# A change to a kernel

A Trainium2 kernel in Tile. Each change is traced through the code before it is run; then its result is given, and at the end why.

## The inputs

From the reference program:

~~~python
D_MODEL = 1024
BATCH = 1
SEQ = 1024
DEPTH = 1
MEM_LEN = 256
MIX_W = 512
N_BRANCH = 3
S5_GROUP_CH = 16
S5_GROUPS = MIX_W // S5_GROUP_CH
S5_STATE = 64
GLA_HEADS = 4
GLA_DK = 64
GLA_DV = 128
GLA_GATE_RANK = 16
GLA_TAU = 16.0
GLA_CHUNK = 64
ATT_GROUPS = ((128, 1), (512, 4), (2048, 16))
ATT_HEADS_PER_GROUP = 4
N_ATT_HEADS = ATT_HEADS_PER_GROUP * len(ATT_GROUPS)
ATT_HEAD_DIM = MIX_W // ATT_HEADS_PER_GROUP
ATT_BLOCK = 128
ALIBI_MAX_EXP = 8.0
X_HEADS = 4
X_HEAD_DIM = D_MODEL // X_HEADS
D_FF = 4 * D_MODEL
RMS_EPS = 1e-6
PROJ_WIDTHS = (MIX_W,
               GLA_HEADS * GLA_DK,
               GLA_HEADS * GLA_DK,
               GLA_HEADS * GLA_DV,
               GLA_GATE_RANK,
               GLA_HEADS * GLA_DV,
               N_ATT_HEADS * ATT_HEAD_DIM,
               N_ATT_HEADS * ATT_HEAD_DIM,
               N_ATT_HEADS * ATT_HEAD_DIM,
               N_BRANCH * D_MODEL)
D_IN = sum(PROJ_WIDTHS)
~~~

The reference program's inputs, by name, type and shape:

~~~text
x: float32 [1, 1024, 1024]
mem: float32 [1, 256, 1024]
g_mix: float32 [1, 1024]
w_in: float32 [1, 1024, 9744]
s5_a_re: float32 [1, 32, 64]
s5_a_im: float32 [1, 32, 64]
s5_log_step: float32 [1, 32]
s5_b_re: float32 [1, 32, 64, 16]
s5_b_im: float32 [1, 32, 64, 16]
s5_c_re: float32 [1, 32, 16, 64]
s5_c_im: float32 [1, 32, 16, 64]
s5_d: float32 [1, 512]
w_glu: float32 [1, 512, 512]
b_glu: float32 [1, 512]
w_gla_gate: float32 [1, 16, 256]
b_gla_gate: float32 [1, 256]
g_gla_out: float32 [1, 128]
w_branch: float32 [1, 3, 512, 1024]
w_out: float32 [1, 1024, 1024]
g_mem: float32 [1024]
g_cross: float32 [1, 1024]
w_xq: float32 [1, 1024, 1024]
w_xkv: float32 [1, 1024, 2048]
w_xo: float32 [1, 1024, 1024]
g_mlp: float32 [1, 1024]
w_up: float32 [1, 1024, 4096]
w_down: float32 [1, 4096, 1024]
g_final: float32 [1024]
~~~

## The kernel

This version passes the check below. Parts that the changes do not touch are left out, as marked.

~~~python
import math
from contextlib import ExitStack
import numpy as np
import concourse.bass as bass
import concourse.tile as tile
from concourse import mybir
F32 = mybir.dt.float32
F32R = mybir.dt.float32r
U8 = mybir.dt.uint8
AF = mybir.ActivationFunctionType
ALU = mybir.AluOpType
AX = mybir.AxisListType
PSUM = bass.MemoryType.PSUM
DRAM = bass.MemoryType.DRAM
P = 128
D = 1024
SEQ = 1024
NT = SEQ // P
KD = D // P
# ... lines 20 to 26 left out
NCH = SEQ // L5
# ... lines 28 to 30 left out
GV_AT = 1
DEF2 = 4
LOOK = 3
A_S, A_2, A_K, B_K, M_K, H0_S, E_K = 2, 1, 6, 1, 4, 4, 7
OUT = (NT, P, KD, P)
NWAIT = 2
S5_SAVED = {"GTr": [4, 128], "GTi": [4, 128], "CLr": [576], "CLi": [576], "Tz": [8, 128], "ctab": [516], "stab": [516]}
# ... lines 38 to 44 stand in the diff
GLA_LV = (0, 2, 4, 6)
GLA_OUT = (0, 2, 4, 5, 7, 9)
GLA_O1 = 4
GLA_PER = 16
GATES_EARLY = [(1, j) for j in range(4)] + [(0, j) for j in range(4)] + [(2, 0)]
class Sides:
    def __init__(self):
        self.live = []
    def add(self, gen, rate):
        s = [gen, rate, 0.0]
        self.live.append(s)
        return s
    def tick(self, w=1.0):
        for s in list(self.live):
            s[2] += s[1] * w
            while s[2] >= 1.0 and s in self.live:
                s[2] -= 1.0
                self._step(s)
    def _step(self, s):
        try:
            next(s[0])
        except StopIteration:
            self.live.remove(s)
    def finish(self, s):
        while s in self.live:
            self._step(s)
def body(tc, I, out):
    nc = tc.nc
    PE, V, S, G, SP = nc.tensor, nc.vector, nc.scalar, nc.gpsimd, nc.sync
    es = ExitStack()
    uid = [0]
    def T(pool, shape, tag, dt=F32, bufs=None):
        uid[0] += 1
        return pool.tile(shape, dt, tag=tag, name=f"{tag}_{uid[0]}", bufs=bufs)
    def pool(name, **kw):
        return tc.tile_pool(name=name, bufs=1, **kw)
    def open_pool(name, **kw):
        cm = pool(name, **kw)
        p = cm.__enter__()
        return p, lambda: cm.__exit__(None, None, None)
    cst = es.enter_context(pool("cst"))
    wp = es.enter_context(pool("wp"))
    slot = es.enter_context(pool("slot"))
    ev = es.enter_context(pool("ev"))
    pm = es.enter_context(tc.tile_pool(name="pm", bufs=3, space=PSUM))
    pq = es.enter_context(tc.tile_pool(name="pq", bufs=5, space=PSUM))
    dr = es.enter_context(tc.tile_pool(name="dr", bufs=1, space=DRAM))
    es.enter_context(tc.manual_schedule())
    def mtile(shape):
        return T(pm, shape, "m")
    def qtile(shape):
        return T(pq, shape, "q")
    def tt(eng, o, a, b, op):
        return eng.tensor_tensor(out=o, in0=a, in1=b, op=op)
    def mul(o, a, b, eng=None):
        return tt(eng or V, o, a, b, ALU.mult)
    def add(o, a, b, eng=None):
        return tt(eng or V, o, a, b, ALU.add)
    def sub(o, a, b, eng=None):
        return tt(eng or V, o, a, b, ALU.subtract)
    def ts(o, a, s1, op0, s2=None, op1=None, eng=None):
        kw = {} if op1 is None else dict(op1=op1)
        return (eng or V).tensor_scalar(out=o, in0=a, scalar1=s1, scalar2=s2, op0=op0, **kw)
    def stt(o, a, s, b, op0, op1):
        return V.scalar_tensor_tensor(out=o, in0=a, scalar=s, in1=b, op0=op0, op1=op1)
    def act(o, a, f, **kw):
        return S.activation(o, a, f, **kw)
    def f(ap):
        return ap.bitcast(F32)
# ... lines 114 to 121 stand in the diff
        x = T(npool, [P, KD, P], "x", bufs=4)
        q.dma_start(x, I["x"][t])
        xs.append(x)
    p0_x(0, SP)
    gv = T(cst, [P, 5, KD], "gv")
    G.dma_start(gv, I["c_g"])
    ident = T(cst, [P, P], "ident")
    S.dma_start(ident, I["c_ident"])
    lmask = T(cst, [P, 7 * 64], "lmask", U8)
    mhalf = T(cst, [P, 16], "mhalf")
    V.memset(mhalf, -0.5)
# ... lines 133 to 138 stand in the diff
    V.memset(hsum, 0.0)
    V.memset(hsum[0:64, 0:1], 1.0)
    V.memset(hsum[64:128, 1:2], 1.0)
    def tr(o, a):
        n = a.shape[0]
        PE.transpose(o, a, ident[:n, :n])
    A_hi = T(slot, [P, KD * SEQ], "A_hi", F32R)
    A_lo = T(slot, [P, KD * SEQ], "A_lo", F32R)
    H = [a.rearrange("p (k n) -> p k n", k=KD) for a in (A_hi, A_lo)]
    H2 = [a.rearrange("p (h k n) -> p h k n", h=2, k=KD) for a in (A_hi, A_lo)]
    sides = Sides()
# ... lines 150 to 157 stand in the diff
    def win(c0, n=256):
        plan(kp(w_in[:, c0:c0 + n]), 0)
    for j in range(2):
        win(C_LR + 264 * j, 264)
    for c in (C_U, C_U + 256, C_GQ, C_GK):
        win(c)
    for i, (n, j) in enumerate(GATES_EARLY):
# ... lines 165 to 168 left out
    plan(kp(I["w_glu"]))
    plan(kp(I["w_branch"][0, :, 0:512]))
    plan(kp(I["w_branch"][1, :, 0:512]))
    for n in (0, 1):
        plan(kp(I["w_branch"][n, :, 512:1024]))
    for ip in range(2):
        for g in range(3):
            c = (4 * g + 2 * ip) * P
            plan([kp(w_in[:, x + c:x + c + P]) for x in (C_AQ, C_AK)], 0)
            win(C_AV + c)
            plan([kp(w_in[:, x + c + P:x + c + 2 * P]) for x in (C_AQ, C_AK)], 0)
    for j in (1, 2, 3):
        win(C_GT + 2 * D + 256 * j)
    for j in range(2):
        plan(kp(I["w_branch"][2, :, 512 * j:512 * (j + 1)]))
    for nm, nb, g in (("w_out", 4, None), ("w_xkv", 8, 1), ("w_xq", 4, 2), ("w_xo", 4, None)):
# ... lines 185 to 195 stand in the diff
            self.i = 0
            self.n_load = 0
# ... lines 198 to 203 stand in the diff
                self.load()
            self.begin(0)
        def load(self):
            i, half = divmod(self.n_load, 2)
# ... lines 208 to 227 stand in the diff
            n = k * c
            for q in range(4):
                self.todo.append((hi[:, q * n // 4:(q + 1) * n // 4], lo[:, q * n // 4:(q + 1) * n // 4], q, n // 4, gains[i], k // 4))
        def tick(self):
            if self.todo:
                hi, lo, q, n, g, nk = self.todo.pop(0)
                raw = self.raw[0][:, q % 2 * n:q % 2 * n + n]
                if g is None:
                    split(hi, lo, raw)
                else:
                    for k in range(nk):
                        c = slice(k * n // nk, (k + 1) * n // nk)
                        gk = gv[:, g, nk * q + k:nk * q + k + 1]
                        act(hi[:, c], raw[:, c], AF.Copy, scale=gk)
                        stt(lo[:, c], raw[:, c], gk, f(hi[:, c]), ALU.mult, ALU.subtract)
# ... lines 243 to 253 stand in the diff
            return [x[:, :k * c].rearrange("p (k c) -> p k c", k=k) for x in (hi, lo)]
    ws = Stream()
    clock = [0.0, 0]
    TICK = 1280.0
    late = []
    def defer(fn, n=1):
        late.append((clock[1] + n, fn))
    def flush():
        while late:
            late.pop(0)[1]()
    def spend(ns):
        clock[0] += ns
        while clock[0] >= TICK:
            clock[0] -= TICK
            clock[1] += 1
            while late and late[0][0] <= clock[1]:
                late.pop(0)[1]()
            if clock[1] % 2 == 0:
                ws.tick()
            sides.tick()
    def gemm(ps, lhs, rhs, K, first=True, last=True):
        for k in range(K):
# ... lines 276 to 278 left out
            for d in rh.shape[1:]:
                n *= d
            ns = max(107.0, n / 2.4)
            mm(ps, lh, rh, start=(first and k == 0), stop=False)
            mm(ps, lh, rl, start=False, stop=False)
            mm(ps, ll, rh, start=False, stop=(last and k == K - 1))
# ... lines 285 to 294 left out
        ps = qtile([P, 16])[:, :len(cols)]
# ... lines 296 to 307 left out
        ps = qtile([P, dg.shape[1]])
# ... lines 309 to 312 left out
        act(sq, x, AF.Square, scale=SCN)
        V.tensor_reduce(out=dst, in_=sq.rearrange("p k n -> p n k"), op=ALU.add, axis=AX.X)
# ... lines 315 to 349 left out
    def r_evac(j, t, ps):
        c0, n = (16, 248) if j == 0 else (0, 264)
        d0 = 0 if j == 0 else 248
# ... lines 353 to 366 left out
    def s5a(p, prm):
        N = 16
        def t_(n=N):
            return T(p, [P, n], f"s5t{uid[0]}")
        are, aim, lst, dD, i32, Br, Bi, Cr, Ci = prm
# ... lines 372 to 381 left out
        act(rho, er, AF.Exp, scale=8.0)
# ... lines 383 to 417 left out
        def cmul(dst, a, b, n):
            d, s1, s2 = slice(*dst), slice(*a), b
# ... lines 420 to 422 left out
            t1, t2 = tmp1[:, :, :n], tmp2[:, :, :n]
# ... lines 424 to 434 left out
        t1 = T(p, [P, N, 16], "wt1")
# ... lines 436 to 452 left out
        for _ in range(3):
# ... lines 454 to 565 left out
        for i, nm in enumerate(("s5_b_re", "s5_b_im", "s5_c_re", "s5_c_im")):
# ... lines 567 to 574 left out
        ps = (mtile if i is None or i % 2 else qtile)([P, 264])
# ... lines 576 to 596 left out
    def roots(pieces, got, need):
        for pi, (a, b) in enumerate(pieces):
# ... lines 599 to 614 left out
    HALVES = [(0, 512), (512, 1024)]
# ... lines 616 to 650 left out
    for _ in lload:
# ... lines 652 to 657 left out
        for _ in range(4 // (NT - NI)):
            ws.tick()
        p1_gemm(t, 1, None)
    def fm(w, evac, rhs, nf=2, nh=2, K=KD, width=512, mid=None):
        for h in range(nh):
            for fi in range(nf):
                if h == 1 and fi == 0 and mid is not None:
                    mid()
                ps = mtile([P, width])
                gemm(ps, both(lambda x, k: w[x][:, k, fi * P:(fi + 1) * P]), both(lambda x, k: rhs(x, k, h)), K)
                evac(fi, h, ps)
    def fmH(w, evac):
        fm(w, evac, lambda x, k, h: H[x][:, k, h * 512:(h + 1) * 512])
    def tm(w, evac, lhs, n=256, K=KD, nt=NT, pre=None):
# ... lines 672 to 677 left out
    def s5b(p, GH):
        got = [{} for _ in range(5)]
        def load(qd, names):
            if qd > 3:
                return
            for n in names:
                if n == "Ug":
                    got[qd][n] = t = T(p, [P, 8, P], n, bufs=2)
                    u = U_d[qd].rearrange("(g c) (s k) -> s c g k", c=16, s=L5)
                    for s in range(L5):
                        SP.dma_start(t[s * 16:(s + 1) * 16], u[s])
                    continue
                t = got[qd][n] = T(p, [P] + S5_SAVED[n], n, bufs=2 if n in ("ctab", "stab") else 1)
                G.dma_start(t, s5_d[n][qd])
# ... lines 692 to 694 left out
        for _ in range(2):
            yield
        for qd in range(4):
# ... lines 698 to 711 left out
            c1, s1 = ctab[:, :, 1:], stab[:, :, 1:]
# ... lines 713 to 731 left out
            c_, s_ = ctab[:, :, 1:NCH], stab[:, :, 1:NCH]
# ... lines 733 to 759 left out
            for q in range(2):
# ... lines 761 to 763 left out
                hi, lo = (g_.rearrange("p (c t) -> p t c", t=L5)[:, 4 * q:4 * q + 4, :] for g_ in gh)
# ... lines 765 to 808 left out
    def gla(p, B, GQ, GK, GV):
# ... lines 810 to 813 left out
        def tpair(tp, base):
            sl = slice(tp * 256, (tp + 1) * 256)
# ... lines 816 to 827 left out
            def e1():
                mul(s["Qe"], s["Qe"], q_)
                act(s["Ke"], s["Ke"], AF.Exp, scale=1.0 / 16)
            def e2():
# ... lines 832 to 834 left out
            def e3():
# ... lines 836 to 889 left out
            def outp(t, o0):
# ... lines 891 to 904 left out
                def ob():
# ... lines 906 to 911 left out
                    st = r["st"] = T(ev, [P, 8], "gst", bufs=2)
# ... lines 913 to 926 left out
                def of():
                    hi = T(ev, [P, 4, P], "e1", F32R, bufs=2)
                    lo = T(ev, [P, 4, P], "e2", F32R, bufs=2)
# ... lines 930 to 939 left out
        ev_list.sort(key=lambda e: (e[0], e[1]))
        now = 0
        for tick, _, fn in ev_list:
# ... lines 943 to 946 left out
    def u_evac(j):
        ub = T(gin, [P, 2, L5, NCH], "GK" if j else "GQ")
        def fn(fi, h, ps):
            ps, rb = (x.rearrange("p (c s) -> p s c", s=L5) for x in (ps, RSB[:, h * 512:(h + 1) * 512]))
            mul(ub[:, fi, :, h * 64:(h + 1) * 64], ps, rb)
            if h:
                SP.dma_start(U_d[2 * j + fi], ub[:, fi].rearrange("p s c -> p (s c)"))
        return fn
    sd_r = sides.add(roots(HALVES[1:], {"in": 9}, 0), 1.0)
    for j in range(2):
        fm(ws.next(), u_evac(j), lambda x, k, h: H[x][:, k, h * 512:(h + 1) * 512],
           mid=(lambda: sides.finish(sd_r)) if j == 0 else None)
    GQ = T(gin, [P, 2, SEQ], "GQ")
    GK = T(gin, [P, 2, SEQ], "GK")
    GV = T(gin, [P, NT, 512], "GV")
    GB = T(gin, [P, 2, SEQ], "B")
    fmH(ws.next(), lambda fi, h, ps: stt(GQ[:, fi, h * 512:(h + 1) * 512], ps, 0.125, RSB[:, h * 512:(h + 1) * 512], ALU.mult, ALU.mult))
    fmH(ws.next(), lambda fi, h, ps: mul(GK[:, fi, h * 512:(h + 1) * 512], ps, RSB[:, h * 512:(h + 1) * 512]))
    def gate_evac(n, j):
        def fn(fi, h, ps):
            o = T(ev, [P, 512], {1: "e1", 2: "e1", 3: "e2"}.get(2 * h + fi, "e3") if (n, j) == (2, 3) else "e3", bufs=2)
            mul(o, ps, RSB[:, h * 512:(h + 1) * 512])
            SP.dma_start(GT_d[n, 2 * j + fi, :, h * 512:(h + 1) * 512], o)
        return fn
    for n, j in GATES_EARLY[:GV_AT]:
        fmH(ws.next(), gate_evac(n, j))
    sides.finish(sd_s5a)
    close_s5a()
    gtp, close_gt = open_pool("gtmp", side="right")
    sd_gla = [sides.add(gla_prep(gtp, GB), RATE["gprep"])] + [sides.add(gla(gtp, GB, GQ, GK, GV), RATE["gla"])]
    for j in range(2):
        tm(ws.next(), lambda t, ps: ts(GV[:, t, 256 * j:256 * (j + 1)], ps, RSC[:, t:t + 1], ALU.mult), lambda x, k, t: H[x][:, k, t * P:(t + 1) * P])
    def p2():
        while any(x in sides.live for x in sd_gla):
            yield
        close_gt()
# ... lines 983 to 989 stand in the diff
        G.dma_start(bgl, I["b_glu"])
        close_s5()
    sd_p2 = sides.add(p2(), 1.0)
# ... lines 993 to 999 stand in the diff
        sl = slice(h * 512, (h + 1) * 512)
        sg = T(ev, [P, 512], "e1", bufs=2)
        act(sg, ps, AF.Sigmoid, bias=bgl[:, fi:fi + 1])
        y = T(ev, [P, 512], "e2", bufs=2)
        add(y, f(GH[0][:, fi, sl]), f(GH[1][:, fi, sl]))
        mul(y, y, sg)
        defer(lambda: split(YA[0][:, fi, sl], YA[1][:, fi, sl], y))
    fm(ws.next(), glu_evac, lambda x, k, h: GH[x][:, k, h * 512:(h + 1) * 512], nf=4, K=4)
    def yb_load():
        for k in range(4):
            for x in range(2):
                G.dma_start(GH[x][:, k, :], YB_d[x][:, k, :])
                yield
    sd_yb = sides.add(yb_load(), RATE["yb"])
    def branches(jobs, lgbuf):
        flush()
        seq = [(job, fi, h) for job in jobs for h in range(2) for fi in range(4)]
        lgs, ms = {}, {}
        def fetch(i):
            if i < len(seq):
                (n, j), fi, h = seq[i][0][:2], *seq[i][1:]
                lgs[i] = lgbuf(i)
                SP.dma_start(lgs[i], GT_d[n, 4 * j + fi, :, h * 512:(h + 1) * 512])
        def fetch_m(i):
            if i < len(seq) and seq[i][0][3] is not None:
# ... lines 1025 to 1028 left out
        for i, ((n, j, Y, src, dst, before), fi, h) in enumerate(seq):
# ... lines 1030 to 1066 left out
    def att(ip, g, h, q, k, v, O, st):
# ... lines 1068 to 1075 left out
        def stA(h, b):
            first = (b % sub_b) == 0
# ... lines 1078 to 1119 left out
        if h == 1:
            ps = qtile([32, P])
            tr(ps, st.rearrange("p h w b -> p (h w b)"))
            s2 = T(apool, [32, P], "s2", bufs=2)
# ... lines 1124 to 1126 left out
    def merge(ip, O):
        Lt = []
        for _ in range(MW):
            yield
        for g in range(3):
            d = DIL[g]
            L = T(opool, [16, 2, P], f"L{g}")
            src = ST_d[ip][g].rearrange("(h w b) n -> h w (b n)", h=2, w=2)
# ... lines 1135 to 1143 left out
        for _ in range(MW):
            yield
        N = [16, P]
        mn = T(opool, N, "mg0")
        nm = [T(opool, N, f"mga{g}") for g in range(3)]
# ... lines 1149 to 1173 left out
        for _ in range(MW):
# ... lines 1175 to 1185 left out
        for _ in range(MW):
            yield
        for u, (h, c) in enumerate(units):
# ... lines 1189 to 1191 left out
            sl = slice(c * 256, (c + 1) * 256)
# ... lines 1193 to 1205 left out
    def v_columns(v, d):
# ... lines 1207 to 1219 left out
        def evac(fi, h, ps):
            e = T(ev, [P, 512], "e3", bufs=2)
            rb = RSB[:, h * 512:(h + 1) * 512]
            mul(e.rearrange("p (r m) -> p r m", r=d), *(x.rearrange("p (m r) -> p r m", r=d) for x in (ps, rb)))
            defer(lambda: turn(fi, h, e), 2)
# ... lines 1225 to 1230 left out
    for ip in range(2):
        Os_prev, Os = Os, []
        for g in range(3):
            d = DIL[g]
            st = T(apool, [P, 2, 2, 8], "st", bufs=2)
            def qk_block(h):
# ... lines 1237 to 1241 left out
                def fn(fi, h, ps):
                    rb = RSB[:, h * 512:(h + 1) * 512]
                    if d == 1:
                        o, i_ = qk[:, fi, h * 512:(h + 1) * 512], ps
                    else:
                        m = 512 // d
                        o = qk[:, fi, :].rearrange("p (r m) -> p r m", r=d)[:, :, h * m:(h + 1) * m]
                        i_, rb = (x.rearrange("p (m r) -> p r m", r=d) for x in (ps, rb))
# ... lines 1250 to 1267 left out
            O = T(o0pool if g == 0 else opool, [P, 2, SEQ], f"O{g}", bufs=2 if g == 0 else 1)
# ... lines 1269 to 1280 left out
    def p4():
        while prev in sides.live:
# ... lines 1283 to 1291 left out
        YC = state["YC"] = [T(yp, [P, 4, SEQ], f"YC{x}", F32R) for x in range(2)]
        for h in range(2):
            for k in range(4):
                sl = slice(h * 512, (h + 1) * 512)
                split(YC[0][:, k, sl], YC[1][:, k, sl], O0s[k // 2][:, k % 2, sl])
# ... lines 1297 to 1299 left out
    sd_mg = sides.add(p4(), RATE["tail"])
    for j in (1, 2, 3):
        fmH(ws.next(), gate_evac(2, j))
    while "YC" not in state:
        sides._step(sd_mg)
    YC, X, close_y, close_x = (state[x] for x in ("YC", "X", "close_y", "close_x"))
    def m_src(j):
        def src(fi, h):
            m = T(ev, [P, 512], f"e{2 - fi % 2}", bufs=2)
            SP.dma_start(m, M1_d[4 * j + fi, :, h * 512:(h + 1) * 512])
            return m
        return src
    def dst2(j):
        def dst(fi, h, ps, lg, m):
            mul(lg, ps, lg)
            add(m, lg, m, eng=G)
            defer(lambda: split(H2[0][:, h, 4 * j + fi, :], H2[1][:, h, 4 * j + fi, :], m), DEF2)
        return dst
    def lg2(i):
        return RSB[:, i % 2 * 512:(i % 2 + 1) * 512] if i % 4 > 1 else T(ev, [P, 512], "e3", bufs=2)
    branches([(2, j, YC, m_src(j), dst2(j), None) for j in range(2)], lg2)
    sides.finish(sd_mg)
    sides.finish(state["sd_x"])
    flush()
    close_y()
    kvpool, close_kv = open_pool("kv")
# ... lines 1326 to 1331 stand in the diff
    RCM = T(mpool, [P, 2], "RCM")
    def mem_norm():
        for t in range(2):
            x = T(mpool, [P, KD, P], "x")
            G.dma_start(x, I["mem"][t])
            yield
            tile_sq(mpool, x, SSM[:, t * P:(t + 1) * P])
# ... lines 1339 to 1345 left out
        S.copy(RSM, spread(dg))
    sd_mem = sides.add(mem_norm(), 0.2)
    def tn(ap):
        return ap.rearrange("p (t n) -> p t n", n=P)
    def residual(a, b, d, ps):
        c = X[:, a // P:b // P, d, :]
        add(c, c, tn(ps))
# ... lines 1353 to 1359 stand in the diff
        for j in range(nb):
            w = ws.next()
            for pi, (a, b) in enumerate(pieces):
                for fi in range(2):
                    if j == 0 and ready is not None:
                        ready(pi, fi)
                    ps = mtile([P, b - a])
                    gemm(ps, both(lambda x, k: w[x][:, k, fi * P:(fi + 1) * P]), both(lambda x, k: rhs(x, k, pi)), KD)
                    residual(a, b, 2 * j + fi, ps)
                last(j - nb + 1, pi)
    def xsplit(got, need):
        for h in range(2):
            for d in range(KD):
                while got["in"] < need(h, d):
                    yield
                c = X[:, 4 * h:4 * h + 4, d, :]
                hi, lo = (tn(x[:, h, d, :]) for x in H2)
                split(hi, lo, c)
                yield
            got["out"] = h + 1
    got1 = {"in": 0, "out": 0}
    sd_n1 = [sides.add(roots(HALVES, got1, 1), RATE["roots"]), sides.add(xsplit(got1, lambda h, d: h + 1), RATE["norm1"])]
    def last_w_out(j, pi):
        if j == 0:
            got1["in"] = pi + 1
    res_gemm(4, HALVES, lambda x, k, pi: H2[x][:, pi, k, :], last_w_out)
    sides.finish(sd_mem)
    for j in range(4):
        fm(ws.next(), lambda fi, h, ps: mul(KT[j // 2][:, 2 * (j % 2) + fi, :], ps, RSM), lambda x, k, h: MT[x][:, k, :], nh=1, width=MEM)
    for j in range(4):
        tm(ws.next(), lambda t, ps: cps(VM[t][:, 256 * j:256 * (j + 1)], ps, RCM[:, t:t + 1]),
           lambda x, k, t: MT[x][:, k, t * P:(t + 1) * P], nt=2)
    close_m()
# ... lines 1393 to 1398 stand in the diff
    cross = {"done": 0}
    def cross_attention():
        units = [(p, h) for p in range(4) for h in range(4)]
        KS = [a[:, :8 * MEM].rearrange("p (k m) -> p k m", k=8) for a in (A_hi, A_lo)]
        VS = [a[:, 8 * MEM:16 * MEM].rearrange("p (t d) -> p t d", t=2) for a in (A_hi, A_lo)]
        qs, sc, pr_, pt_, po_ = {}, {}, {}, {}, {}
        prs = None
        def ksplit(h):
            split(*(x[:, 2 * h:2 * h + 2, :] for x in KS), KT[h // 2][:, 2 * (h % 2):2 * (h % 2) + 2, :])
        def vsplit(n):
            t, c = n % 2, slice(n // 2 * 512, n // 2 * 512 + 512)
            split(*(x[:, t, c] for x in VS), VM[t][:, c])
        def qsplit(u):
# ... lines 1412 to 1415 left out
            hi, lo = t[:, 0], t[:, 1]
            q = QX[p // 2][:, 2 * h:2 * h + 2, p % 2 * 256:(p % 2 + 1) * 256]
            S.copy(hi, q)
            sub(lo, q, f(hi), eng=G)
            qs[u] = (hi, lo)
        def cA(u):
            p, h = units[u]
            qh, ql = qs.pop(u)
            ps = qtile([P, 2, MEM])
            for t in range(2):
                for i in range(2):
                    a = slice(t * P, (t + 1) * P)
                    kh, kl = (x[:, 2 * h + i, :] for x in KS)
                    mm(ps[:, t, :], qh[:, i, a], kh, start=(i == 0), stop=False)
# ... lines 1430 to 1432 left out
        def cS(u):
            ps = sc[u]
            st = T(ev, [P, 4, 2], "cst", bufs=4)
# ... lines 1436 to 1438 left out
        def cE(u):
            ps, st = sc.pop(u)
# ... lines 1441 to 1444 left out
        def cS2(u):
            pr, st = pr_[u]
# ... lines 1447 to 1449 left out
        def cB(u):
            pr, _ = pr_.pop(u)
# ... lines 1452 to 1512 left out
    def begin_cross():
        cross["side"] = sides.add(cross_attention(), RATE["cross"])
    for j in range(4):
        fm(ws.next(), lambda fi, h, ps: mul(QX[h][:, 2 * j + fi, :], ps, RSB[:, h * 512:(h + 1) * 512]),
           lambda x, k, h: H2[x][:, h, k, :], mid=begin_cross if j == 3 else None)
    def ready(pi, fi):
# ... lines 1519 to 1549 stand in the diff
    def fin(a, b, ss, quick):
        n = (b - a) // P
        for _ in range(0 if quick else 3):
            yield
        r4 = T(ev, [P, 4], "rs4", bufs=3)[:, :n]
        root_a(r4, [[x[:, t:t + P] for x in ss] for t in range(0, b - a, P)])
        for _ in range(2):
# ... lines 1557 to 1559 left out
        ps = spread(dg)
        yield
        if quick:
            S.copy(RSB[:, b - P:b], ps[:, b - a - P:])
        for t in range(n):
            for q in range(0, KD, 4):
                c = X[:, a // P + t, q:q + 4, :]
                pool_ = quick and t == n - 1 and q == 4
                rs = RSB[:, b - P:b] if pool_ else ps[:, t * P:(t + 1) * P]
                mul(c, c, rs.unsqueeze(1).to_broadcast([P, 4, P]), eng=G if pool_ else V)
                store(a // P + t, q, 4, (SP, S)[q // 4] if quick else SP)
                yield
    def down(js, pieces, final):
        ac, w = [acts.pop(j) for j in js], [ws.next()]
        for a, b in pieces:
            group = 4 if len(js) > 1 and a == 0 else 1
            for d0 in range(0, KD, group):
                pss = [qtile([P, b - a]) for _ in range(group)]
                for i in range(len(js)):
                    for x in range(group):
                        d = d0 + x
                        gemm(pss[x], both(lambda x, k: w[i][x][:, k, d * P:(d + 1) * P]),
                             both(lambda x, k: ac[i][x][:, k, a:b]), 2, i == 0, i == len(js) - 1)
                        if i < len(w) < len(js):
                            w.append(ws.next(ahead=False))
                for x in range(group):
                    final(a, b, d0 + x, pss[x])
    def to_x(a, b, d, ps):
        c = X[:, a // P:b // P, d, :]
        add(c, c, tn(ps))
    def to_out(a, b, d, ps):
        c = X[:, a // P:b // P, d, :]
        add(c, c, tn(ps))
        q = RSB[:, a:b] if d == 0 else T(ev, [P, 512], "e3", bufs=2)[:, :b - a]
        act(tn(q), c, AF.Square, scale=SCN)
        if 0 < d < KD - 1:
            add(RSB[:, a:b], RSB[:, a:b], q, eng=G)
        act(c, c, AF.Copy, scale=gv[:, 4, d:d + 1])
        if d == KD - 2 and b == SEQ:
            for x in list(sides.live):
                sides.finish(x)
        if d == KD - 1:
            g = fin(a, b, [RSB[:, a:b], q], b == SEQ)
            if b < SEQ:
                sides.add(g, RATE["fin"])
# ... lines 1605 to 1619 stand in the diff
    i = np.arange(P)
    lm = np.zeros((P, 7, 64), np.float32)
    for li, h in enumerate(LEVELS):
        nb = 64 // h
        iq = (np.arange(nb)[:, None] * 2 * h + h + np.arange(h)[None, :]).reshape(-1)
        lm[:, li, :] = ((i[:, None] // (2 * h) == iq[None, :] // (2 * h)) & (i[:, None] % (2 * h) < h))
    slopes = (2.0 ** (-8.0 * np.arange(1, 13, dtype=np.float32) / 12)).astype(np.float32)
# ... lines 1627 to 1642 left out
def _layout(inp):
    a = {k: np.asarray(v) for k, v in inp.items()}
    sq = {k: (v[0] if v.shape[0] == 1 else v) for k, v in a.items()}
# ... lines 1646 to 1653 left out
    sq["b_glu"] = sq["b_glu"].reshape(4, 128).T
    sq["b_gla_gate"] = sq["b_gla_gate"].reshape(2, 128).T
    for k in ("x", "mem"):
        sq[k] = sq[k].reshape(-1, P, KD, P).transpose(0, 3, 2, 1)
    sq["c_g"] = np.stack([sq[k].reshape(KD, P).T for k in ("g_mix", "g_mem", "g_cross", "g_mlp", "g_final")], 1)
    sq.update(_consts())
    return {k: np.ascontiguousarray(v) for k, v in sq.items()}
# ... lines 1661 to 1667 stand in the diff
        args[name] = nc.dram_tensor(f"in_{name}_dram", a.shape, mybir.dt.from_np(a.dtype), kind="ExternalInput").ap()
    out = nc.dram_tensor("out_0_dram", OUT, F32, kind="ExternalOutput").ap()
    with tile.TileContext(nc) as tc:
        body(tc, args, out)
    r = _run(nc, [arrays], core_ids=[0])
    return np.ascontiguousarray(r.results[0]["out_0_dram"].transpose(0, 3, 2, 1)).reshape(1, SEQ, D)
~~~

## The check

Each version is built for the chip and then run in the instruction-level simulator with its race detector on. The run must end, and the outputs must be finite and agree with the reference within bounds. A version can fail by a data race, a semaphore race, a deadlock, NaN or inf, wrong values, a read of memory that it has not written, or a refusal by the build. The simulator fills memory that was never written with NaN and refuses most reads of bytes that still belong to an earlier tile. Tile gives a tile its slot at its first write; tiles of one tag take their slots in the order in which the code first writes them, while other ready work may be reordered; a deadlock over slots is found when the kernel is built.

## Change 1, to the kernel above

~~~diff
--- before.py
+++ after.py
@@ -38,7 +38,7 @@
 MAGIC = 12582912.0
 PI2 = (6.28125, 0.0019350051879882812, 2 * math.pi - 6.28125 - 0.0019350051879882812)
 PI_IN = float(np.nextafter(np.float32(math.pi), np.float32(0)))
-RATE = {"s5prep": 0.5, "s5a": 1.05, "gprep": 0.7, "gla": 1.0, "s5b": 1.0, "att": 0.75, "merge": 0.75, "tail": 1.8, "loadx": 0.1, "cross": 1.9, "cross2": 2.0, "norm1": 0.8, "norm2": 1.8, "roots": 1.0, "fin": 1.6, "yb": 0.8}
+RATE = {"s5prep": 0.5, "s5a": 1.05, "gprep": 0.7, "gla": 1.0, "s5b": 1.0, "att": 0.75, "merge": 0.75, "tail": 1.8, "loadx": 0.1, "cross": 1.9, "cross2": 2.0, "norm1": 0.8, "norm2": 1.8, "roots": 1.0, "fin": 1.6, "yb": 0.8, "combine": 0.6, "combine2": 1.6, "refill": 1.0}
 GLA_PRE = (0, 2, 4, 6, 8)
 GLA_L0 = 4
 GLA_SP = 2
@@ -114,8 +114,8 @@
     def split(hi, lo, src):
         S.copy(hi, src)
         sub(lo, src, f(hi))
-    def mm(o, l, r, start=True, stop=True):
-        PE.matmul(o, l, r, start=start, stop=stop)
+    def mm(o, l, r, start=True, stop=True, on_top=False):
+        PE.matmul(o, l, r, start=start, stop=stop, skip_group_check=on_top)
     npool, close_n = open_pool("n0", side="right")
     xs = []
     def p0_x(t, q):
@@ -133,6 +133,8 @@
     act(T(cst, [P, 16], "warm"), mhalf, AF.Sigmoid)
     RSB = T(cst, [P, SEQ], "RSB")
     RSC = T(cst, [P, 8], "RSC")
+    bgl = T(cst, [P, 8], "bgl")[:, 0:4]
+    T(ev, [P, 56], "pad")
     ones = T(cst, [P, P], "ones")
     V.memset(ones, 1.0)
     hsum = T(cst, [P, 2], "hsum")
@@ -150,8 +152,13 @@
     state = {}
     blocks, gains = [], []
     def plan(src, g=None):
-        blocks.append(src if isinstance(src, list) else [src])
+        src = src if isinstance(src, list) else [src]
+        k = src[0].shape[1] // 2
+        blocks.append([[x[:, i * k:(i + 1) * k, :] for x in src] for i in range(2)])
         gains.append(g)
+    def plan7(a, b):
+        blocks.append([[a], [b]])
+        gains.append("seven")
     def kp(ap):
         return ap.rearrange("(k p) c -> p k c", p=P)
     w_in = I["w_in"]
@@ -185,11 +192,16 @@
         for j in range(nb):
             plan(kp(I[nm][:, 256 * j:256 * (j + 1)]), g)
     NB = FF // 256
-    for j in range(NB + 1):
-        if j < NB:
-            plan(kp(I["w_up"][:, 256 * j:256 * (j + 1)]), 3)
-        if j:
-            plan(kp(I["w_down"][256 * (j - 1):256 * j, :]))
+    NC7 = 3
+    for j in range(NB):
+        w = kp(I["w_up"][:, 256 * j:256 * (j + 1)])
+        plan7(w[:, 0:4, :], w[:, 4:8, :])
+    for c in range(NC7):
+        for m in range(4):
+            w = I["w_down"][1024 * c:1024 * (c + 1), 256 * m:256 * (m + 1)].rearrange("(k x p) c -> x p k c", x=2, p=P)
+            plan7(w[0], w[1])
+    for j in range(4 * NC7, NB):
+        plan(kp(I["w_down"][256 * j:256 * (j + 1), :]))
     HB = 1056
     class Stream:
         def __init__(self):
@@ -198,6 +210,8 @@
             self.raw = []
             self.hl = {}
             self.todo = []
+            self.sums, self.n_hi, self.n_lo, self.done, self.started = {}, 0, 0, 0, False
+            self.queue7, self.parts, self.pair = [], {}, None
             for x in range(3):
                 if x == 2:
                     p0_x(1, SP)
@@ -208,20 +222,23 @@
             self.n_load += 1
             if i >= len(blocks):
                 return
-            src = blocks[i]
+            src = blocks[i][half]
             k, c = src[0].shape[1], sum(x.shape[2] for x in src)
             r = T(wp, [P, HB], "raw", bufs=3)
-            v = r[:, :k // 2 * c].rearrange("p (k c) -> p k c", k=k // 2)
+            v = r[:, :k * c].rearrange("p (k c) -> p k c", k=k)
             a = 0
             for x in src:
-                SP.dma_start(v[:, :, a:a + x.shape[2]], x[:, half * (k // 2):(half + 1) * (k // 2), :])
+                SP.dma_start(v[:, :, a:a + x.shape[2]], x)
                 a += x.shape[2]
             self.raw.append(r)
         def begin(self, i):
             if i >= len(blocks):
                 return
-            src = blocks[i]
-            k, c = src[0].shape[1], sum(x.shape[2] for x in src)
+            if gains[i] == "seven":
+                self.queue7 += [(i, n) for n in range(7)]
+                return
+            src = blocks[i][0]
+            k, c = 2 * src[0].shape[1], sum(x.shape[2] for x in src)
             hi = T(wp, [P, 2 * HB], "whi", F32R, bufs=2)
             lo = T(wp, [P, 2 * HB], "wlo", F32R, bufs=2)
             self.hl[i] = (hi, lo, k, c)
@@ -243,11 +260,75 @@
                 if q % 2:
                     self.raw.pop(0)
                     self.load()
+                return
+            if self.n_lo < len(self.queue7):
+                self.tick7()
+            elif self.queue7 and self.done >= self.n_lo - 4 and self.i < len(blocks) and gains[self.i] != "seven" and self.i not in self.hl:
+                self.begin(self.i)
+        def quarter(self, half, m):
+            return self.raw[half][:, :4 * 256].rearrange("p (k c) -> p k c", k=4)[:, :, m * P:(m + 1) * P]
+        def tick7(self):
+            if self.n_lo < self.n_hi:
+                n = self.n_lo
+                self.n_lo += 1
+                hi, lo, src = self.parts[n]
+                sub(lo, src, f(hi))
+                if n % 7 == 5:
+                    self.raw.pop(0)
+                    self.load()
+            n = self.n_hi
+            free = n // 4 == 0 or (self.started and self.done >= 4 * (n // 4 - 1))
+            if n < len(self.queue7) and free and (n % 7 in (0, 4, 5) or n in self.sums):
+                if n % 4 == 0:
+                    self.pair = [T(wp, [P, 2 * HB], nm, F32R, bufs=2) for nm in ("whi", "wlo")]
+                hi, lo = (x[:, n % 4 * 512:(n % 4 + 1) * 512].rearrange("p (k c) -> p k c", k=4) for x in self.pair)
+                src = {0: lambda: self.quarter(0, 0), 4: lambda: self.quarter(0, 0), 5: lambda: self.quarter(0, 1)}.get(n % 7, lambda: self.sums.pop(n))()
+                if n % 7 == 2:
+                    self.s2 = src
+                S.copy(hi, src)
+                self.parts[n] = (hi, lo, src)
+                self.n_hi += 1
+            n = self.n_hi
+            while n < len(self.queue7) and n % 7 in (0, 4, 5):
+                n += 1
+            if n >= len(self.queue7) or n in self.sums or n - self.n_hi > 1 or (n % 7 == 1 and self.n_lo < n - 1):
+                return
+            if n % 7 == 6:
+                out = self.s2
+            else:
+                out = T(ev, [P, 512], "e3", bufs=2).rearrange("p (k c) -> p k c", k=4)
+            if n % 7 == 1:
+                add(out, self.quarter(0, 1), self.quarter(1, 1), eng=G)
+                self.s1 = out
+            elif n % 7 == 2:
+                sub(out, self.s1, self.quarter(0, 0), eng=G)
+            elif n % 7 == 3:
+                sub(out, self.quarter(0, 0), self.quarter(0, 1), eng=G)
+                self.raw.pop(0)
+                self.load()
+            else:
+                sub(out, self.quarter(0, 0), out, eng=G)
+            self.sums[n] = out
+        def product(self):
+            self.started = True
+            if self.done % 7 == 0:
+                self.i += 1
+                if self.i < len(blocks) and gains[self.i] == "seven":
+                    self.begin(self.i)
+            while self.n_lo <= self.done:
+                before = (self.n_lo, self.n_hi, len(self.sums))
+                self.tick7()
+                assert before != (self.n_lo, self.n_hi, len(self.sums)), before
+            return self.parts.pop(self.done)[:2]
         def next(self, ahead=True):
             i = self.i
             self.i += 1
             while self.todo:
                 self.tick()
+            if i not in self.hl:
+                self.begin(i)
+                while self.todo:
+                    self.tick()
             if ahead:
                 self.begin(i + 1)
             hi, lo, k, c = self.hl.pop(i)
@@ -983,7 +1064,6 @@
         close_gin()
         ghp, state["close_gh"] = open_pool("gh")
         GH = state["GH"] = [T(ghp, [P, 4, SEQ], f"GH{x}", F32R) for x in range(2)]
-        bgl = state["bgl"] = T(ghp, [P, 4], "bgl")
         s5p, close_s5 = open_pool("s5b")
         sd_p2[1] = RATE["s5b"]
         yield from s5b(s5p, GH)
@@ -993,7 +1073,7 @@
     for n, j in GATES_EARLY[GV_AT:]:
         fmH(ws.next(), gate_evac(n, j))
     sides.finish(sd_p2)
-    GH, bgl = (state[x] for x in ("GH", "bgl"))
+    GH = state["GH"]
     ypool, close_y = open_pool("yy")
     YA = [T(ypool, [P, 4, SEQ], f"YA{x}", F32R) for x in range(2)]
     def glu_evac(fi, h, ps):
@@ -1326,6 +1406,7 @@
     KT = [T(kvpool, [P, 4, MEM], f"kv{x}") for x in range(2)]
     VM = [T(kvpool, [P, D], f"kv{2 + x}") for x in range(2)]
     mpool, close_m = open_pool("mem")
+    T(mpool, [P, 8], "pad")
     MT = [T(mpool, [P, KD, MEM], f"MT{x}", F32R) for x in range(2)]
     SSM = T(mpool, [P, MEM], "SSM")
     RSM = T(mpool, [P, MEM], "RSM")
@@ -1353,7 +1434,7 @@
         if d == 0:
             act(tn(RSB[:, a:b]), c, AF.Square, scale=SCN)
             return
-        q = T(ev, [P, 512], "e3", bufs=2)[:, :b - a]
+        q = T(ev, [P, 512], "e2", bufs=2)[:, :b - a]
         act(tn(q), c, AF.Square, scale=SCN)
         add(RSB[:, a:b], RSB[:, a:b], q, eng=G)
     def res_gemm(nb, pieces, rhs, last, ready=None):
@@ -1393,6 +1474,7 @@
     for x in sd_n1:
         sides.finish(x)
     cpool, close_c = open_pool("crs")
+    T(cpool, [P, 8], "pad")
     QX = [T(cpool, [P, 8, 512], f"qx{x}") for x in range(2)]
     OX = []
     SC = 1.0 / 16
@@ -1519,31 +1601,220 @@
         cross["side"][1] = RATE["cross2"]
         while cross["done"] < (2, 3, 4)[pi]:
             sides._step(cross["side"])
-    got2 = {"in": 0, "out": 0}
+    ORD = (1, 5, 6, 7, 2, 4, 3)
+    mis, close_mis = open_pool("mis", side="right")
+    ng = T(cst, [P, 4], "ng")
+    ts(ng, gv[:, 3, 0:4], -1.0, ALU.mult)
+    BQ = {i: [a[:, n * 2048:(n + 1) * 2048] for a in (A_hi, A_lo)] for n, i in enumerate(ORD[:4])}
+    def bq(i, k):
+        return [x[:, k * 512:(k + 1) * 512] for x in BQ[i]]
+    def msb(tag="fm"):
+        return T(mis, [P, 512], "fm", bufs=6) if tag == "fm" else T(ev, [P, 512], tag, bufs=2)
+    got2 = {"in": 0, "j": 0, "free": False, "end": False}
     sd_n2 = []
+    filled = {}
+    def combine():
+        def gk(k):
+            return gv[:, 3, k:k + 1]
+        def x(h, d):
+            return X[:, 4 * h:4 * h + 4, d, :]
+        def gsplit(i, k, src, g):
+            hi, lo = (tn(y) for y in bq(i, k))
+            act(hi, src, AF.Copy, scale=g)
+            stt(lo, src, g, f(hi), ALU.mult, ALU.subtract)
+        while got2["j"] < 2:
+            yield
+        t1 = []
+        for k in range(4):
+            gsplit(1, k, x(0, k), gk(k))
+            y = msb("e1")
+            act(tn(y), x(1, k), AF.Copy, scale=gk(k))
+            t1.append(msb())
+            stt(tn(t1[k]), x(0, k), ng[:, k:k + 1], tn(y), ALU.mult, ALU.add)
+            yield
+            split(*bq(5, k), t1[k])
+            yield
+        for ks, ready in (((0, 1), "free"), ((2, 3), "end")):
+            while not got2[ready]:
+                yield
+            for k in ks:
+                z = msb("e2")
+                stt(tn(z), x(1, k + 4), gk(k + 4), tn(t1[k]), ALU.mult, ALU.subtract)
+                split(*bq(6, k), z)
+                stt(tn(t1[k]), x(0, k + 4), gk(k + 4), tn(z), ALU.mult, ALU.subtract)
+                yield
+            for k in ks:
+                y = msb("e1")
+                act(tn(y), x(1, k), AF.Copy, scale=gk(k))
+                stt(tn(y), x(1, k + 4), gk(k + 4), tn(y), ALU.mult, ALU.subtract)
+                split(*bq(7, k), y)
+                yield
+        filled[6] = filled[7] = True
+        for k in range(4):
+            gsplit(2, k, x(0, k + 4), gk(k + 4))
+            yield
+        filled[2] = True
+        for k in range(4):
+            hi, lo = bq(4, k)
+            S.copy(hi, t1[k])
+            sub(lo, t1[k], f(hi), eng=G)
+            yield
+        filled[4] = True
+        for k in range(4):
+            y = msb()
+            hi, lo = bq(3, k)
+            act(tn(y), x(1, k + 4), AF.Copy, scale=gk(k + 4))
+            S.copy(hi, y)
+            sub(lo, y, f(hi), eng=G)
+            yield
+        filled[3] = True
+    sd_c = sides.add(combine(), RATE["combine"])
     def last_xo(j, pi):
         if j == -1 and pi == 2:
-            sd_n2.append(sides.add(xsplit(got2, lambda h, d: (0 if d < 6 else 1, 1 if d < 6 else 3)[h]), RATE["norm2"]))
             sd_n2.append(sides.add(roots(THIRDS, got2, 1), RATE["roots"]))
+        if pi == 2:
+            got2["j"] = j + 4
         if j == 0:
             got2["in"] = pi + 1
+            got2["free"] = True
     res_gemm(4, THIRDS, lambda x, k, pi: OX[pi - 1][:, x, k, :] if pi else H2[x][:, 1, k, :], last_xo, ready)
     close_c()
+    close_kv()
     fpool, close_f = open_pool("ffn")
-    while got2["out"] < 1:
-        sides._step(sd_n2[0])
+    for n, i in enumerate(ORD[4:]):
+        BQ[i] = [T(fpool, [P, 2048], f"b{n}{x}", F32R) for x in range(2)]
+    got2["end"] = True
+    sd_c[1] = RATE["combine2"]
+    ACT_d = T(dr, [NC7, 7, 4, P, 512], "ACT_d")
+    ACR_d = T(dr, [NB - 4 * NC7, 2, 2, P, 512], "ACR_d")
+    fills, loads = [], []
+    def refill():
+        while len(loads) < 5 and len(loads) < len(fills):
+            r = msb()
+            SP.dma_start(r, fills[len(loads)][2])
+            loads.append(r)
+        if not fills or fills[0][0] > ws.done:
+            return False
+        _, key, _, (hi, lo) = fills.pop(0)
+        r = loads.pop(0)
+        S.copy(hi, r)
+        sub(lo, r, f(hi), eng=G if filled.get("n", 0) % 3 == 2 else V)
+        filled["n"] = filled.get("n", 0) + 1
+        if not fills or fills[0][1] != key:
+            filled[key] = True
+        return True
+    def refilling():
+        while True:
+            refill()
+            yield
+    def need(key):
+        while not filled.get(key):
+            if key in (2, 3, 4, 6, 7) and sd_c in sides.live:
+                sides._step(sd_c)
+            else:
+                assert refill(), key
+    def seven(key, on):
+        def prod(i, ps, first, mid=None):
+            need(key(i))
+            hi, lo = ws.product()
+            for k in range(4):
+                bh, bl = bq(i, k)
+                mm(ps, hi[:, k, :], bh, start=(first and k == 0), stop=False, on_top=not first)
+                mm(ps, hi[:, k, :], bl, start=False, stop=False, on_top=not first)
+                mm(ps, lo[:, k, :], bh, start=False, stop=(k == 3), on_top=not first)
+                if k == 1 and mid is not None:
+                    mid()
+                if k < 3:
+                    spend(3 * 512 / 2.4)
+            clock[0] += 3 * 512 / 2.4
+            ws.done += 1
+        a = mtile([P, 512])
+        prod(1, a, True)
+        d = qtile([P, 512])
+        prod(5, d, True)
+        b = mtile([P, 512])
+        prod(6, b, True)
+        u, v = msb("e1"), msb("e1")
+        S.copy(u, b)
+        def with_u():
+            add(u, u, a)
+            on[0](u)
+        c = qtile([P, 512])
+        prod(7, c, True, with_u)
+        add(v, u, c)
+        on[1](v, d)
+        prod(2, a, False)
+        on[2](a)
+        prod(4, c, False)
+        on[3](u, c)
+        prod(3, d, False)
+        on[4](u, v, d)
+    filled[1] = filled[5] = True
+    R0, R1 = RSB[:, 0:512], RSB[:, 512:1024]
+    def up(j):
+        c, n = divmod(j, 4)
+        whole = c == NC7
+        st = {}
+        def put(i, src):
+            if whole:
+                return
+            SP.dma_start(ACT_d[c, i - 1, n], src)
+        def put2(fi, h, src):
+            if whole:
+                SP.dma_start(ACR_d[n, fi, h], src)
+        def relu2(o, src, rb):
+            stt(o, src, 0.0, rb, ALU.max, ALU.mult)
+            act(o, o, AF.Square)
+        def on_v(v, d):
+            if j == 0:
+                for x in sd_n2:
+                    sides.finish(x)
+            add(v, v, d)
+            relu2(v, v, R1)
+            put(3, v)
+            put2(1, 1, v)
+        def on_11(a):
+            st["r"] = r = msb("e2")
+            relu2(r, a, R0)
+            put(1, r)
+            put2(0, 0, r)
+        def on_21(u, c_):
+            st["w"] = w = msb("e2")
+            add(w, c_, u)
+            relu2(w, w, R0)
+            put(2, w)
+            put2(1, 0, w)
+        def on_12(u, v, d):
+            add(u, u, d)
+            relu2(u, u, R1)
+            put2(0, 1, u)
+            if whole:
+                return
+            def sums():
+                r, w = st["r"], st["w"]
+                t1, t2, t4 = msb(), msb(), msb()
+                sub(t1, u, r, eng=G)
+                sub(t2, v, t1, eng=G)
+                sub(u, v, u, eng=G)
+                sub(t4, w, t2, eng=G)
+                for i, t in ((5, t1), (6, t2), (7, u), (4, t4)):
+                    put(i, t)
+            defer(sums)
+        seven(lambda i: i, (lambda u: None, on_v, on_11, on_21, on_12))
+    def down7(c, m):
+        d0, d1 = 2 * m, 2 * m + 1
+        def x(h, d):
+            return X[:, 4 * h:4 * h + 4, d, :]
+        def to(h, d, t, eng=None):
+            add(x(h, d), x(h, d), tn(t), eng=eng)
+        def on_u(u):
+            to(1, d0, u, G)
+            to(0, d1, u, G)
+        def on_v(v, d):
+            to(1, d1, d)
+            to(1, d1, v, G)
+        seven(lambda i: (c, i), (on_u, on_v, lambda a: to(0, d0, a), lambda u, c_: to(0, d1, c_), lambda u, v, d: to(1, d0, d)))
     acts = {}
-    def up(j):
-        a = [T(fpool, [P, 2, SEQ], f"ac{x}", F32R, bufs=2) for x in range(2)]
-        def evac(fi, h, ps):
-            r = T(ev, [P, 512], "e2", bufs=2)
-            stt(r, ps, 0.0, RSB[:, h * 512:(h + 1) * 512], ALU.max, ALU.mult)
-            act(r, r, AF.Square)
-            sl = slice(h * 512, (h + 1) * 512)
-            defer(lambda: split(a[0][:, fi, sl], a[1][:, fi, sl], r))
-        fm(ws.next(), evac, lambda x, k, h: H2[x][:, h, k, :],
-           mid=(lambda: [sides.finish(x) for x in sd_n2]) if j == 0 else None)
-        acts[j] = a
     def store(t, q, n, eng):
         k = slice(q, q + n)
         eng.dma_start(out[t][:, k, :], X[:, t, k, :])
@@ -1605,15 +1876,41 @@
                 return
             for _ in g:
                 pass
-    up(0)
-    for j in range(NB - 1):
-        up(j + 1)
-        flush()
-        if j < NB - 2:
-            down([j], HALVES, to_x)
+    def refills(block, tail):
+        n0 = 7 * block
+        c = (block - NB + 1) // 4
+        if not tail:
+            for p_, i in enumerate(ORD):
+                for k in range(4):
+                    fills.append((n0 + p_ + 1, (c, i), ACT_d[c, i - 1, k], bq(i, k)))
+            return
+        for n in range(NB - 4 * NC7):
+            acts[4 * NC7 + n] = a = [x.rearrange("p (f n) -> p f n", f=2) for x in BQ[ORD[n]]]
+            for fi in range(2):
+                for h in range(2):
+                    fills.append((n0 + n + 1, ("tail", n), ACR_d[n, fi, h], [x[:, fi, h * 512:(h + 1) * 512] for x in a]))
+    sd_f = None
+    for j in range(NB):
+        if j == NB - 1:
+            flush()
+            refills(j, False)
+            sd_f = sides.add(refilling(), RATE["refill"])
+        up(j)
+    flush()
+    for c in range(NC7):
+        for m in range(4):
+            if m == 3:
+                refills(NB + 4 * c + 3, c == NC7 - 1)
+            down7(c, m)
+    for j in range(4 * NC7, NB - 2):
+        need(("tail", j - 4 * NC7))
+        down([j], HALVES, to_x)
+    for j in range(NB - 2, NB):
+        need(("tail", j - 4 * NC7))
+    sides.live.remove(sd_f)
     down([NB - 2, NB - 1], THIRDS, to_out)
     close_f()
-    close_kv()
+    close_mis()
     close_x()
     es.close()
 def _consts():
@@ -1661,7 +1958,7 @@
 def kernel(**inputs):
     import concourse.bacc as _bacc
     from concourse.bass_utils import run_bass_kernel_spmd as _run
-    nc = _bacc.Bacc("TRN2", target_bir_lowering=False, num_devices=1)
+    nc = _bacc.Bacc("TRN2", target_bir_lowering=False, num_devices=1, dynamic_dma_scratch_size=4096)
     arrays, args = {}, {}
     for name, a in _layout(inputs).items():
         arrays[f"in_{name}_dram"] = a
~~~

### Trace

1. The diff in order.
 - `RATE` gains three keys, and `mm` gains `on_top` → `skip_group_check`.
 - `bgl` moves to `cst`. Unwritten `pad` tiles enter `ev`, `mem` and `crs`.
 - `plan` stores two K halves; `plan7` and gain "seven" are new. The w_up/w_down order changes.
 - `Stream` gets `tick7`, `product` and a late `begin`. It uses tags `raw`(3), `whi`/`wlo`(2) and `e3`(2).
 - `residual` moves from `e3` to `e2`.
 - The MLP becomes seven-product multiplication: `combine`, `refill`, `seven`, `up`, `down7`, pool `mis` (`fm` ×6), DRAM `ACT_d`/`ACR_d`, operands `BQ` in A_hi/A_lo and `fpool`.
 - `close_kv` moves earlier, and the DMA scratch becomes 4096.

2. Is the algebra right? Write W blocks as A11=quarter(0,0), A21=quarter(0,1), A12 and A22 from the second half.
 - n%7=1: A21+A22=S1. 2: S1−A11=S2. 3: A11−A21=S3, then `raw.pop(0)`. 4: A12. 5: A22. 6: `sub(out, self.quarter(0, 0), out)` = A12−S2=S4.
 - `ORD` = 1,5,6,7,2,4,3 pairs these with B11, T1, T2, T3, B21, T4, B22.
 - `combine` forms t1=B12−B11, z=B22−t1, y=B22−B12, and t1:=B21−z, which is −T4.
 - In `seven`, u=P6+P1, v=u+P7, v+P5=C22, a=P1+P2=C11, u+(P7−P4)=C21 and u+(P5+P3)=C12. With T4 negated every sign fits.

3. Do the down operands match? `up(j)` makes features 256j+128fi. The w_down rearrange "(k x p)" puts row 256k+128x+p in half x, chunk k, so k=n and x=fi.
 - `put` sends r to 1, w to 2, v to 3, w−t2 to 4, u−r to 5, v−t1 to 6, v−u to 7.
 - `down7` adds u to C12 and C21, d=P5 and v to C22, then a, c and d. Each output receives its full sum.

4. Does `tick7` reuse e3 too early? Trips from zero:
 - T1: hi0, S1 (slot A). T2: lo0, hi1, S2 (slot B). T3: lo1, hi2, then S3 in A, after lo1, the last S1 reader.
 - T4: lo2, hi3; n runs to 6, difference 2, so return. T5: lo3, hi4, S4 in place in B, after lo2. T6: lo4, hi5. T7: lo5, pop, hi6; S1' is refused because n_lo=6<7. T8: lo6, hi7, S1'.
 - lo precedes hi within each tick, so n_lo=n_hi before every hi, and no reader trails its overwriter. `raw` pops likewise follow all five readers of each half. Other e3 writers are absent here: `residual` now uses e2, and `to_out` comes after the last sum.

5. Can `whi` be overwritten under a product? Group g needs `done >= 4 * (g - 1)`, so groups up to g−2 are already issued.
 - Group 1 needs `started`, hence the last w_xo GEMM is issued.
 - 28 blocks ×7 = 196 = 49 groups. At n_lo=196 and done≥192 the elif begins the first plain block in group 47's slot. `i` was advanced at done=189 to that block. Otherwise `next` begins it.
 - The `product` assertion: each stalled state either makes a sum or moves hi, since done=n implies `free`. Closed.

6. Is bq(1)/bq(5) written before `filled[1] = filled[5] = True` is trusted? `combine` starts when got2["j"]≥2, after w_xo block 1.
 - Two more blocks remain. Per block: 2·(5120+2560+2560)=20480 ns, 16 ticks of 1280. 32 ticks at 0.6 give about 19 steps; the first loop needs 8. It is issued well before `up(0)`, assuming the omitted GEMM lines spend that time.
 - d=0..3 are complete by then, and KS/VS in columns 0–4095 are finished because `ready` steps cross attention to done=4 at block 0.

7. bq(6)/(7) lie in columns 4096–8191, which w_xo piece 0 reads as H2[:,1]. `free` is set after piece 0 of the last block, so its reads are issued first; k=0,1 need d=4,5, done in block 2. k=2,3 wait for `end`. `need` steps `combine` for 2,3,4,6,7.

8. e1: u and v occupy both slots during `seven`. `combine` takes e1 only before `filled[6]`, which `need(6)` forces before u is first written. After that it takes only y tiles from `fm`, beside the four t1 taken before, and t1 are last read in the bq(4) loop. `sums` is deferred one tick and runs inside the next prod(1), before the next u. Closed.

9. PSUM accumulation: a gets start=True in product 1, is read by VectorE in `with_u`, then receives product 2 with start=False. The Trainium skill's PSUM page says VectorE reads and writes leave has_written alone, and an unstarted matmul adds where the bit is set. Each tile owns a full bank (3+5=8), so no other `first_mm` clears it. c and d behave the same; Tile orders each read before the next matmul. VectorE operands include at most one PSUM tensor each, and GpSimd operands (raw, u, v, X, t1 among them) are all SBUF.

10. Refill: gate n0+p+1 for block 15 is 105+p+1, so bq(i) is overwritten only after that block's last read of it. `refills(NB + 4c + 3)` gives c+1 and n0=7·block. At down7(0,0), done=112 clears gate 106. Loads hold at most 5 of 6 `fm` slots, and whole-block `up` makes no sums. Tail gates 190–193 are below 196. `sd_f` is removed before `to_out` finishes the sides, so the endless generator causes no hang.

11. Space at w_xo, bytes: slot 65536, wp 12672+2·16896=46464, kv 16384, crs 32768+32=32800, X 32768, e1–e3 12288, fm 12288: 218528. The printed cst tiles add about 6000 and small ev tiles about 500, giving about 225000. The limit is a little below 229376−4096=225280. OX and the remaining cst, ev and cross tiles are in omitted lines, so the total cannot be closed. Later, `fpool` is 6·8192=49152, no more than kv+crs, so no later peak arises. The shrunken scratch matches a deliberately fitted budget; whether 4096 suffices for the GpSimd descriptors is not shown.

12. Pools: crs, kv close in stack order before `ffn`; `mis` on the right closes before X. `bgl` is loaded by `G.dma_start(bgl, I["b_glu"])` before glu. The pads are never read. `q` tiles: d and c are live with at most a few root tiles among five.

13. Forecast: no fault follows from the printed lines. The riskiest new access is the read of bq(1)/bq(5) behind an unconditional flag, closed by the 32-tick count in step 6. The leftover doubt is the tight space and reduced scratch, which would be a refusal. A pass is expected.

Verdict before the run: it passes the check (chance of passing: 77 in 100).

### Result

The version passed the check. It also gave the right result on a Trainium2 chip.

## Why change 1 passed

A near version deadlocked:

~~~text
DeadlockException: Deadlock detected!
Tile raw_2127_14196 (needed by I-14197, InstDMACopy from kernel.py::231) is waiting for a slot of tag 'raw' of pool 'wp' (bufs=3); all of that tag's slots are held by raw_2085_13831, raw_2090_13876, raw_2112_14069.
Tile whi_2116_14111 (needed by I-14113, InstTensorCopy from kernel.py::288) is waiting for a slot of tag 'whi' of pool 'wp' (bufs=2); all of that tag's slots are held by whi_2080_13800, whi_2105_14027.
If the tiles on a line above must be live at the same time, raise bufs= for their tag or give some of them another tag.
  line 1967, in kernel: with tile.TileContext(nc) as tc:
~~~

From that version to this one:

~~~diff
--- before.py
+++ after.py
@@ -115,6 +115,6 @@
         S.copy(hi, src)
         sub(lo, src, f(hi))
-    def mm(o, l, r, start=True, stop=True):
-        PE.matmul(o, l, r, start=start, stop=stop)
+    def mm(o, l, r, start=True, stop=True, on_top=False):
+        PE.matmul(o, l, r, start=start, stop=stop, skip_group_check=on_top)
     npool, close_n = open_pool("n0", side="right")
     xs = []
@@ -278,5 +278,5 @@
                     self.load()
             n = self.n_hi
-            free = n // 4 == 0 or (n // 4 == 1 and self.started) or self.done >= 4 * (n // 4 - 1)
+            free = n // 4 == 0 or (self.started and self.done >= 4 * (n // 4 - 1))
             if n < len(self.queue7) and free and (n % 7 in (0, 4, 5) or n in self.sums):
                 if n % 4 == 0:
@@ -1720,7 +1720,7 @@
             for k in range(4):
                 bh, bl = bq(i, k)
-                mm(ps, hi[:, k, :], bh, start=(first and k == 0), stop=False)
-                mm(ps, hi[:, k, :], bl, start=False, stop=False)
-                mm(ps, lo[:, k, :], bh, start=False, stop=(k == 3))
+                mm(ps, hi[:, k, :], bh, start=(first and k == 0), stop=False, on_top=not first)
+                mm(ps, hi[:, k, :], bl, start=False, stop=False, on_top=not first)
+                mm(ps, lo[:, k, :], bh, start=False, stop=(k == 3), on_top=not first)
                 if k == 1 and mid is not None:
                     mid()
~~~

The place most easily broken is group 1's first write into `whi`. Group 0 takes one of the tag's two slots while the last w_xo block still holds the other, and that block's matmuls read it until its GEMM ends.

The line that protects it is `free = n // 4 == 0 or (self.started and self.done >= 4 * (n // 4 - 1))`. `started` is set only in `product`, which is first called from `up(0)`, after `res_gemm`.

The near version had `(n // 4 == 1 and self.started) or self.done >= 4 * (n // 4 - 1)`. For n // 4 == 1 the last clause is `done >= 0`, always true, so `started` guarded nothing.

The fifth tick of the last block's roughly eight therefore issued `S.copy(hi, src)` for n=4. Counting down that hunk puts this copy at the message's kernel.py::288: whi_2116_14111 waits while two `whi` tiles hold both slots, likely the last w_xo block's and group 0's. The waiting copy on ScalarE, and the queued `sub(lo, src, f(hi))` on VectorE, then likely hold back work behind them that the remaining w_xo matmuls need; the message names no waiting PSUM tile, so which work that is is not shown. The `raw` wait follows, likely from the later pop and load.

The deciding rule, that a tile waits for a slot whose release depends on later instructions, comes from the code and the message.

The trace in hindsight. Step 5 decided it: group 1 "needs `started`, hence the last w_xo GEMM is issued".

Step 4 is false at "T5: lo3, hi4, S4 in place": in the last w_xo block the gate is closed, so the fifth tick does lo3 only and hi4 waits until `product` has set `started`. Its order of readers still holds. Step 4 is also false at "all five readers of each half": the second half has six, S1, hi4, lo4, S4, hi5 and lo5, and its pop still follows all of them.

Step 6 is false at "2·(5120+2560+2560)=20480": `max(107.0, n / 2.4)` gives 2568 per 256-wide piece, so 20512; two blocks still give 32 ticks. That step also rested on the left-out spending lines and `THIRDS`.

The result settles step 11's doubt on space and on the 4096 scratch, whose remaining terms were left out; the chip run also gave the right result.

To carry over. When a prefetcher takes double-buffered slots from a tag that an older consumer still holds, evaluate the gate at the smallest group index: an `or` clause that becomes `done >= 0` there cancels the start guard and can deadlock at build.
